# A change to a kernel

A Trainium2 kernel in raw Bass. Each change is traced through the code before it is run; then its result is given, and at the end why.

## The inputs

From the reference program:

~~~python
D_MODEL = 1024
BATCH = 1
SEQ = 1024
DEPTH = 1
DEC_BATCH = 8
DEC_SEQ = 8
PAST_LEN = 256
PAGE_SIZE = 128
HEAD_DIM = 64
N_HEADS = D_MODEL // HEAD_DIM
H_A = (3 * N_HEADS) // 8
G_B = N_HEADS // 4
H_C = N_HEADS - H_A - G_B
W_A = H_A * HEAD_DIM
W_B = G_B * HEAD_DIM
W_C = H_C * HEAD_DIM
MIX_WIDTH = W_A + W_B + W_C
GDN_CONV = 4
GDN_CHUNK = 64
CHUNK = 128
FOX_QBLOCK = 128
D_FF = 2816
FFN_CONV = 3
N_IN = 4 * W_A + 2 * H_A + 2 * W_B + 3 * W_C + H_C
EPS = 1e-6
NEG_INF = -1e30
kernel_name = 'hymba_gdn_gmlp_fox_convffn_step'
~~~

The reference program's inputs, by name, type and shape:

~~~text
x_prompt: float32 [1, 1024, 1024]
x_sample: float32 [8, 8, 1024]
state_gdn_conv: float32 [1, 8, 3, 1152]
state_gdn_S: float32 [1, 8, 6, 64, 64]
cache_fox_k: float32 [1, 20, 128, 6, 64]
cache_fox_v: float32 [1, 20, 128, 6, 64]
cache_fox_logf: float32 [1, 20, 128, 6]
state_ffn_conv: float32 [1, 8, 2, 5632]
page_table: int32 [8, 2]
c_prompt: float32 [1, 1024]
c_sample: float32 [8, 1024]
w_ada: float32 [1, 1024, 6144]
b_ada: float32 [1, 6144]
g_pre_mix: float32 [1, 1024]
g_post_mix: float32 [1, 1024]
g_pre_ffn: float32 [1, 1024]
g_post_ffn: float32 [1, 1024]
w_in: float32 [1, 1024, 3218]
w_out: float32 [1, 1024, 1024]
gdn_conv_w: float32 [1, 4, 1152]
gdn_A_log: float32 [1, 6]
gdn_dt_bias: float32 [1, 6]
gdn_norm_g: float32 [1, 64]
chunk_ln_g: float32 [1, 256]
chunk_ln_b: float32 [1, 256]
chunk_w_s: float32 [1, 4, 128, 128]
chunk_b_s: float32 [1, 4, 128]
fox_f_bias: float32 [1, 6]
w_up: float32 [1, 1024, 5632]
ffn_conv_w: float32 [1, 3, 5632]
w_down: float32 [1, 2816, 1024]
~~~

## The kernel

This version passes the check below. Parts that the changes do not touch are left out, as marked.

~~~python
from contextlib import ExitStack
import concourse.bass as bass
import numpy as np
from concourse import mybir
F32 = mybir.dt.float32
BF16 = mybir.dt.bfloat16
F32R = mybir.dt.float32r
I32 = mybir.dt.int32
ACT = mybir.ActivationFunctionType
ALU = mybir.AluOpType
AX = mybir.AxisListType
P = 128
D = 1024
KD = D // P
SEQ = 1024
NT = SEQ // P
NBATCH = 8
SSEQ = 8
NSAMP = NBATCH * SSEQ
TOK = SEQ + NSAMP
HD = 64
H_A, G_B, H_C = 6, 4, 6
W_A, W_B, W_C = H_A * HD, G_B * HD, H_C * HD
PAIRS = H_A // 2
# ... lines 25 to 31 left out
EPS = 1e-6
# ... lines 33 to 49 left out
C_ROW48 = C_PAIR + PAIRS * P
C_CAUS = C_ROW48 + H_C * SSEQ
# ... lines 52 to 58 stand in the diff
    i, j = np.arange(P)[:, None], np.arange(P)[None, :]
    c[:, C_ID:C_ID + P] = i == j
# ... lines 61 to 71 left out
    for h in range(H_C):
        for q in range(SSEQ):
            r = h * SSEQ + q
            caus = np.full((NBATCH, NBATCH, SSEQ), NEG, np.float32)
            for b in range(NBATCH):
                caus[b, b, :q + 1] = 0
            c[r, C_CAUS:C_CAUS + NBATCH * NSAMP] = caus.reshape(-1)
            c[r, C_OWN + h * HD:C_OWN + (h + 1) * HD] = 1
# ... lines 80 to 85 stand in the diff
    r[:H_A, 0:SEQ:P] = 0
    r[:, SEQ::SSEQ] = 0
    r[H_A:, 0] = 0
    return r
class Chain:
    def __init__(self, eng, sem, base=0):
        self.eng, self.sem, self.base, self.n = eng, sem, base, 0
    def link(self, ins, K=None):
        self.n += 1
        ins.then_inc(self.sem, 1)
        if K:
            wait_apart(self.eng, K, (self.sem, self.base + self.n))
        else:
            self.eng.wait_ge(self.sem, self.base + self.n)
def wait_apart(eng, K, *waits):
    waits = [(sem, n if isinstance(n, int) else eng.snap(eng.to_reg(n))) for sem, n in waits]
    eng.wait_ge(K.cst_in, 32)
    for sem, n in waits:
        eng.wait_ge(sem, n)
def after(eng, sem, n):
    if not (isinstance(n, int) and n <= 0):
        eng.wait_ge(sem, n)
# ... lines 108 to 119 left out
def flat(ap):
    return ap.rearrange("p a n -> p (a n)")
class Kernel:
    pass
def modulation(nc, ctx, K):
    with ExitStack() as own:
        sem = stage_semaphores(nc, own)
        sb = lambda n, s, d=F32: own.enter_context(nc.sbuf_tensor(n, s, d))
# ... lines 128 to 143 left out
        def _(sp):
# ... lines 145 to 150 left out
            sp.dma_start(K.cst[:], K.cst_d).then_inc(K.cst_in, 16)
# ... lines 152 to 193 left out
        def _(act):
            act.wait_ge(c_in, 16)
            act.activation(csT[:], cT[:], ACT.Silu).then_inc(c_silu, 1)
            def evict(g, k, first):
# ... lines 198 to 201 left out
                act.activation(mr[:, k], ps[k][0:NSEQ, :], ACT.Copy).then_inc(mod_out, 1)
# ... lines 203 to 239 left out
def token_projection(nc, ctx, K):
    with ExitStack() as own:
        sem = stage_semaphores(nc, own)
        sb = lambda n, s, d=F32: own.enter_context(nc.sbuf_tensor(n, s, d))
# ... lines 244 to 247 left out
        ss = sb("tp_ss", [P, 2, 4])
        mhalf = sb("tp_mhalf", [P, 1])
# ... lines 250 to 264 left out
        sumsq, ms_set, r_set, xn_set, x_turned = sem("sumsq"), sem("ms_set"), sem("r_set"), sem("xn_set"), sem("x_turned")
# ... lines 266 to 310 left out
        def _(pool):
# ... lines 312 to 317 left out
            def stage(t, k, rows):
                wait_apart(pool, K, (sumsq, t + 1))
                pool.tensor_scalar(ss[0:rows, k, 1:2], ss[0:rows, k, 0:1], 1.0 / D, EPS, ALU.mult, ALU.add).then_inc(ms_set, 1)
                pool.wait_ge(ms_set, t + 1)
                pool.tensor_tensor(ss[0:rows, k, 2:3], ss[0:rows, k, 1:2], mhalf[0:rows], ALU.pow).then_inc(r_set, 1)
# ... lines 323 to 335 left out
        def _(act):
            def stage(t, k, rows):
                act.wait_ge(x_in[k], 8 * (t - k) + 16)
                act.activation(junk[0:rows], xt[0:rows, k], ACT.Square, accum_out=ss[0:rows, k, 0:1]).then_inc(sumsq, 1)
                act.wait_ge(r_set, t + 1)
                act.activation(xt[0:rows, k], xt[0:rows, k], ACT.Copy, scale=ss[0:rows, k, 2:3]).then_inc(xn_set, 1)
# ... lines 342 to 355 left out
        def _(dve):
            def stage(t, k, rows):
                dve.wait_ge(x_turned, t + 1)
                after(dve, vc_mm, t - 1)
                after(dve, h_copied, t - 1)
                made = gain_shift(dve, K, 0, psX, hs[:, k], rows)
                if rows == P:
                    made[0].then_inc(h_set, 1)
                else:
                    chain = Chain(dve, h_chain)
                    half = len(made) // 2
                    for n, (o, a, b, op) in enumerate(made):
                        ins = dve.tensor_tensor(o, a, b, op)
                        if n == half - 1:
                            chain.link(ins)
                    ins.then_inc(h_set, 1)
# ... lines 372 to 395 left out
        def _(pe):
            def stage(t, k, rows):
                pe.wait_ge(xn_set, t + 1)
                after(pe, h_set, t)
                for kk in range(KD):
                    last = pe.transpose(psX[:, kk, 0:rows], xt[0:rows, k, kk * P:(kk + 1) * P],
                                        K.ident[0:rows, 0:rows])
                last.then_inc(x_turned, 1)
# ... lines 404 to 431 left out
        sb = lambda n, s, d=F32: own.enter_context(nc.sbuf_tensor(n, s, d))
# ... lines 433 to 479 left out
            def tile(i, slot, turn):
                pe.wait_ge(w_in[slot], 4 * (i - slot) + 16)
                after(pe, fm_out, i - 1)
                for kk in range(KD):
                    for n, (c, w) in enumerate(((0, 512), (512, 512), (SEQ, NSAMP))):
                        last = pe.matmul(ps[turn][:, n, 0:w], wf[:, slot, kk, :], K.hT[:, kk, c:c + w],
                                         start=(kk == 0), stop=(kk == KD - 1))
                last.then_inc(fm_mm, 1)
# ... lines 488 to 512 left out
            def tile(i, k):
                after(pool, conv_set, i - 1)
                pool.tensor_copy(zs[:, k, :, 0:TAPS_A - 1], prev[:, bass.ds(i, 1)].rearrange("p a b n -> p (a b) n"))\
                    .then_inc(halo_set, 1)
                pool.wait_ge(fm_out, i + 1)
                pool.tensor_copy(flat(pst[:, bass.ds(i, 1)]), zp[:, k, SEQ:SEQ + TAPS_A - 1]).then_inc(st_copied, 1)
                pool.tensor_copy(sst[:, bass.ds(i, 1)].rearrange("p a b n -> p (a b) n"), zs[:, k, :, SSEQ:])\
                    .then_inc(st_copied, 1)
# ... lines 521 to 629 left out
def forgetting_attention(nc, ctx, K):
    with ExitStack() as own:
        sem = stage_semaphores(nc, own)
        sb = lambda n, s, d=F32: own.enter_context(nc.sbuf_tensor(n, s, d))
# ... lines 634 to 637 left out
        sel = sb("fa_sel", [H_C, 2, P])
# ... lines 639 to 648 left out
        staged, nb_mm, nb_set, s_mm, p_set = (sem("fa_" + n) for n in "staged nb_mm nb_set s_mm p_set".split())
        max_set, t_mm, near_set, far_set, pv_mm, o_set, ot_mm, ot_set = (
# ... lines 651 to 654 left out
        def _(pool):
            def stage(j):
                after(pool, s_mm, j * U)
                pool.tensor_copy(sel[:], K.cst[0:H_C, bass.ds(j * 2 * P + C_HEAD, 2 * P)].rearrange("p (a n) -> p a n", a=2))
                pool.tensor_copy(qs[:], flat(K.qkc[:, bass.ds(j, 1), 0:SEQ]))
                pool.tensor_copy(ks[:], flat(K.qkc[:, bass.ds(j + PAIRS, 1), 0:SEQ])).then_inc(staged, 1)
# ... lines 661 to 783 left out
def cached_attention(nc, ctx, K):
    with ExitStack() as own:
        sem = stage_semaphores(nc, own)
        sb = lambda n, s, d=F32: own.enter_context(nc.sbuf_tensor(n, s, d))
# ... lines 788 to 831 left out
        def _(pool):
# ... lines 833 to 835 left out
            def stage(b, k):
                after(pool, ca_s, b)
                after(pool, ca_p, b)
                for e in range(2):
                    r = slice(e * HD, (e + 1) * HD)
                    for j in range(PAIRS):
                        h = 2 * j + e
                        last = pool.tensor_copy(qb[r, k, j, h * SSEQ:(h + 1) * SSEQ],
                                                K.qkc[r, j, bass.ds(b * SSEQ + SEQ, SSEQ)])
                    last.then_inc(halves, 1)
                    pool.wait_ge(halves, 2 * b + e + 1)
                pool.tensor_copy(mk[:, k, PAST:KEYS], K.cst[0:R, bass.ds(b * NSAMP + C_CAUS, NSAMP)]).then_inc(q_set, 1)
# ... lines 848 to 892 left out
        def _(act):
            with act.Fori(0, NBATCH // 2) as i:
# ... lines 895 to 898 left out
                for k in range(2):
# ... lines 900 to 903 left out
                    act.activation(pt[0:NSAMP, k, NPAGE, :], psT[k][0:NSAMP, NPAGE * R:3 * R], ACT.Copy).then_inc(ca_pt, 1)
# ... lines 905 to 911 left out
        def _(dve):
            dve.memset(one[:], 1.0).then_inc(clear_d, 1)
            dve.wait_ge(clear_d, 1)
            with dve.Fori(0, NBATCH // 2) as i:
# ... lines 916 to 934 left out
                for k in range(2):
# ... lines 936 to 938 left out
                    dve.tensor_tensor(om[:, k], psV[k][0:R, 0:W_C], K.cst[0:R, C_OWN:C_OWN + W_C], ALU.mult).then_inc(ca_om, 1)
def delta_rule(nc, ctx, K):
    with ExitStack() as own:
        sem = stage_semaphores(nc, own)
        sb = lambda n, s, d=F32: own.enter_context(nc.sbuf_tensor(n, s, d))
# ... lines 944 to 953 stand in the diff
        ex = sb("dr_ex", [P, H, P])
        lt = sb("dr_lt", [P, H, P])
        at = sb("dr_at", [P, H, P])
        ot = sb("dr_ot", [P, 2, H, P])
        T = sb("dr_T", [P, H, P])
        TT = sb("dr_TT", [P, H, P])
# ... lines 960 to 965 stand in the diff
        S0 = sb("dr_S0", [P, PAIRS, NBATCH, HD])
        pick = sb("dr_pick", [NSAMP, 2, NBATCH, HD])
        sel = sb("dr_selv", [NSAMP, 2, H, HD])
        A = [own.enter_context(nc.psum_tensor(f"dr_A{g}", [P, 512], F32)) for g in range(2)]
# ... lines 970 to 990 stand in the diff
            sp.wait_ge(s_set, NT + 1)
            sp.dma_start(K.p_S, S[:]).then_inc(s_out, 16)
            sp.wait_ge(s_set, NT + H + 1)
            sp.dma_start(K.s_S, S0[:]).then_inc(s_out, 16)
# ... lines 995 to 1029 stand in the diff
                        pool.wait_ge(x_mm, 2 * (LV - 1) * t + max(1, 2 * (l - 2)))
                    mask = K.cst[0:n, C_LVL + l * P:C_LVL + l * P + n].unsqueeze(1).broadcast_to([n, H, n])
                    pool.tensor_tensor(ot[0:n, l % 2, :, 0:n], lt[0:n, :, 0:n], mask, ALU.mult).then_inc(ot_set, 1)
                    if l == 1:
# ... lines 1034 to 1051 stand in the diff
                        last = pe.transpose(bank[0:n, j * P:(j + 1) * P], stg[:, PAIRS * i + j, 0:n], K.ident)
                    last.then_inc(qkv_turned, 1)
                for h in range(H):
                    last = pe.matmul(M[h % 2][0:n, (h // 2) * n:(h // 2 + 1) * n],
                                     K.cst[0:H, C_HEAD + h * P:C_HEAD + h * P + n], K.gr[:, bass.ds(t * P, n)],
                                     start=True, stop=True)
                last.then_inc(gcb_mm, 1)
                for i, (src, bank, s, v) in enumerate(((qk[0:n, 0], B[1], qk_set, t + 1), (qk[0:n, 1], C[0], qk_set, t + 1),
                                                       (kx[0:n, 0], C[1], kb_set, 2 * t + 1), (kx[0:n, 1], B[0], kb_set, 2 * t + 2))):
                    pe.wait_ge(s, v)
                    if i == 3:
                        pe.wait_ge(vb_set, t + 1)
# ... lines 1064 to 1066 left out
                    last.then_inc(tr_mm, 1)
                pe.wait_ge(tra_set, 2 * t + 2)
                pe.wait_ge(trd_set, 2 * t + 1)
                pe.wait_ge(dd_set, t + 1)
                for dst, rhs in ((A, 2), (M, 0)):
                    for g in range(2):
                        for x in range(G3):
                            h = 2 * x + g
                            r = slice((h % 2) * HD, (h % 2 + 1) * HD)
# ... lines 1076 to 1081 stand in the diff
                        last = pe.transpose(A[g][0:n, x * n:(x + 1) * n], ot[0:n, 0, 2 * x + g, 0:n], K.ident[0:n, 0:n])
                    last.then_inc(t1_mm, 1)
                X0 = 2 * (LV - 1) * t
                for l in range(1, nl):
                    pe.wait_ge(ot_set, LV * t + l + 1)
                    for g in range(2):
                        pe.wait_ge(t_set, 2 * LV * t + 2 * l + g - 1)
                        for x in range(G3):
                            h = 2 * x + g
# ... lines 1091 to 1096 stand in the diff
                            h = 2 * x + g
                            c = slice(x * n, (x + 1) * n)
                            if l < nl - 1:
                                pe.matmul(B[g][0:n, c], TT[0:n, h, 0:n], X[0:n, h, 0:n], start=True, stop=True)
                            last = pe.matmul(C[g][0:n, c], X[0:n, h, 0:n], TT[0:n, h, 0:n], start=True, stop=True)
                        last.then_inc(y_mm, 1)
            def weights(t, n, nl):
                pe.wait_ge(t_set, 2 * LV * t + 2 * nl)
                pe.wait_ge(kx_set, t + 1)
                pe.wait_ge(ata_set, t + 1)
                for h in range(H):
                    r = slice((h % 2) * HD, (h % 2 + 1) * HD)
# ... lines 1109 to 1126 stand in the diff
                    r = slice((h % 2) * HD, (h % 2 + 1) * HD)
                    c = slice((h // 2) * HD, (h // 2 + 1) * HD)
                    bank = (M[1], B[0])[h % 2]
                    pe.matmul(bank[:, c], TT[:, h, :], kx[:, 4, h, :], start=True, stop=False)
                    last = pe.matmul(bank[:, c], wT[r, h // 2, :], S[r, h // 2, :], start=False, stop=True)
                last.then_inc(vn_mm, 1)
                pe.wait_ge(vn_set, t + 1)
                pe.wait_ge(at_set, t + 1)
                pe.wait_ge(trd_set, 2 * t + 2)
                for h in range(H):
                    r = slice((h % 2) * HD, (h % 2 + 1) * HD)
                    c = slice((h // 2) * HD, (h // 2 + 1) * HD)
                    pe.matmul(A[h % 2][:, c], tr[r, 3, h // 2, :], S[r, h // 2, :], start=True, stop=False)
                    last = pe.matmul(A[h % 2][:, c], at[:, h, :], vn[:, h, :], start=False, stop=True)
                last.then_inc(o_mm, 1)
                for h in range(H):
                    r = slice((h % 2) * HD, (h % 2 + 1) * HD)
# ... lines 1144 to 1150 stand in the diff
            for h in range(H):
                last = pe.matmul(M[1][0:n, h * HD:(h + 1) * HD], TT[0:n, h, 0:n], kx[0:n, 4, h, :], start=True, stop=True)
            last.then_inc(vn_mm, 1)
            pe.wait_ge(w_set, t + 1)
            pe.wait_ge(trd_set, 2 * t + 2)
            pe.wait_ge(s0_in, 16)
            banks = (B[0], B[1])
            for m in range(2 * H):
                h, src = m % H, (wT[:] if m < H else tr[:, 3])
# ... lines 1160 to 1164 left out
            pe.wait_ge(vn_set, t + 1)
            pe.wait_ge(at_set, t + 1)
            for h in range(H):
                last = pe.matmul(A[0][0:n, h * HD:(h + 1) * HD], at[0:n, h, 0:n], vn[0:n, h, :], start=True, stop=True)
            last.then_inc(o_mm, 1)
            for h in range(H):
                r = slice((h % 2) * HD, (h % 2 + 1) * HD)
                pe.wait_ge(own_set, 2 * H + h + 1)
                if h >= 2:
# ... lines 1174 to 1193 stand in the diff
                        act.wait_ge(x_mm, X0 + 2 * (l - 1) + g + 1)
                        act.activation(X[0:n, g::2, 0:n], heads(A[g][0:n, 0:G3 * n], n), ACT.Copy)\
                            .then_inc(x_set, 1)
# ... lines 1197 to 1245 stand in the diff
                        .then_inc(trd_set, 1)
                dve.wait_ge(e_set, t + 1)
                for g in range(2):
                    hs = slice(g, H, 2)
                    dve.wait_ge(lt_mm, 4 * t + g + 1)
                    dve.tensor_tensor(lt[0:n, hs, 0:n], heads(A[g][0:n, 0:G3 * n], n), ex[0:n, hs, 0:n], ALU.mult)\
                        .then_inc(lt_set, 1)
                for g in range(2):
                    hs = slice(g, H, 2)
                    dve.wait_ge(lt_mm, 4 * t + g + 3)
                    ins = dve.tensor_tensor(at[0:n, hs, 0:n], heads(M[g][0:n, 0:G3 * n], n), ex[0:n, hs, 0:n], ALU.mult)
                ins.then_inc(ata_set, 1)
                dve.wait_ge(ot_set, LV * t + 1)
                eye = K.ident[0:n, 0:n].unsqueeze(1)
                chain.link(dve.tensor_tensor(TT[0:n, :, 0:n], eye.broadcast_to([n, H, n]), ot[0:n, 0, :, 0:n], ALU.subtract))
                for g in range(2):
                    hs = slice(g, H, 2)
                    dve.wait_ge(t1_mm, 2 * t + g + 1)
                    dve.tensor_tensor(T[0:n, hs, 0:n], eye.broadcast_to([n, G3, n]), heads(A[g][0:n, 0:G3 * n], n),
                                      ALU.subtract).then_inc(t_set, 1)
                X0 = 2 * (LV - 1) * t
                for l in range(1, nl):
                    for g in range(2):
                        hs = slice(g, H, 2)
                        dve.wait_ge(y_mm, X0 + 2 * (l - 1) + g + 1)
                        if l < nl - 1:
                            dve.tensor_tensor(T[0:n, hs, 0:n], T[0:n, hs, 0:n], heads(B[g][0:n, 0:G3 * n], n), ALU.subtract)
# ... lines 1273 to 1298 stand in the diff
            banks = (B[0], B[1])
            own_chain = Chain(dve, own_chain_s)
            for m in range(2 * H):
                dve.wait_ge(own_mm, m + 1)
                own_chain.link(dve.tensor_tensor(pick[:, m % 2], banks[m % 2][0:n, :].rearrange("p (b v) -> p b v", b=NBATCH),
# ... lines 1304 to 1307 left out
            dve.wait_ge(vn_mm, t + 1)
            dve.tensor_tensor(vn[0:n], M[1][0:n, 0:W_A].rearrange("p (h d) -> p h d", h=H), sel[:, 0], ALU.add)\
                .then_inc(vn_set, 1)
            dve.wait_ge(vn_set, t + 1)
            for h in range(H):
                r = slice((h % 2) * HD, (h % 2 + 1) * HD)
                if h >= 2:
                    dve.wait_ge(s_mm, NT + h - 1)
                dve.tensor_tensor(pick[:, h % 2], vn[0:n, h, :].unsqueeze(1).broadcast_to([n, NBATCH, HD]), blk, ALU.mult)\
                    .then_inc(own_set, 1)
                gl = K.gl[r, h // 2, 8:16].unsqueeze(2).broadcast_to([HD, NBATCH, HD])
                own_chain.link(dve.tensor_tensor(S0[r, h // 2], S0[r, h // 2], gl, ALU.mult))
                dve.wait_ge(s_mm, NT + h + 1)
# ... lines 1321 to 1329 stand in the diff
        sb = lambda n, s, d=F32: own.enter_context(nc.sbuf_tensor(n, s, d))
        wo = sb("op_w", [P, KD, D])
# ... lines 1332 to 1337 left out
        ss = sb("op_ss", [P, 2, 8])
        mhalf = sb("op_mhalf", [P, 1])
# ... lines 1340 to 1358 left out
        def _(sp):
            sp.dma_start(wo[:], K.w_out_d).then_inc(w_in, 16)
            sp.dma_start(gp[:], K.gpost_d[0:1].broadcast_to([P, D])).then_inc(g_in, 16)
            sp.dma_start(gg[:, 0], K.scr[0:1, 2 * D:3 * D].broadcast_to([P, D])).then_inc(g_in, 16)
# ... lines 1363 to 1370 left out
        def _(pool):
            pool.memset(mhalf[:], -0.5).then_inc(half_set, 1)
            pool.wait_ge(half_set, 1)
            def stage(t, k, rows):
                after(pool, mm, t - 1)
                pool.tensor_copy(ms[:, k, :, 0:rows], K.hT[:, :, bass.ds(t * P, rows)]).then_inc(staged, 1)
# ... lines 1377 to 1410 left out
        def _(pe):
            pe.wait_ge(w_in, 16)
            def gemm(t, k, rows):
                pe.wait_ge(staged, t + 1)
# ... lines 1415 to 1437 left out
        def _(act):
            def step(t, k, rows):
                act.wait_ge(mm, t + 1)
                act.activation(junk[0:rows], psO[k][0:rows, :], ACT.Square, accum_out=ss[0:rows, k, 0:1]).then_inc(sq_set, 1)
                act.wait_ge(x1_set, t + 1)
                act.activation(junk[0:rows], x1[0:rows, k], ACT.Square, accum_out=ss[0:rows, k, 4:5]).then_inc(sq1_set, 1)
# ... lines 1444 to 1463 left out
        def _(dve):
# ... lines 1465 to 1479 left out
            def h2(t, k, rows):
# ... lines 1481 to 1485 left out
                else:
                    chain = Chain(dve, h2_chain)
                    for n, (o, a, b, op) in enumerate(made):
                        ins = dve.tensor_tensor(o, a, b, op)
# ... lines 1490 to 1502 left out
def ffn_up(nc, ctx, K, yT):
    with ExitStack() as own:
        sem = stage_semaphores(nc, own)
        sb = lambda n, s, d=F32: own.enter_context(nc.sbuf_tensor(n, s, d))
# ... lines 1507 to 1519 left out
        w_hi_set, w_lo_set, small_in, mm, out, halo, chain_s, gelu_set, y_set, zero_set, st_out = (sem("fu_" + n) for n in (
# ... lines 1521 to 1546 left out
            def tile(i, slot):
                pe.wait_ge(w_hi_set, i + 1)
                pe.wait_ge(w_lo_set, i + 1)
                after(pe, out, i - 1)
                for kk in range(KD):
                    for m, (w, h) in enumerate(((w_hi, K.h_hi), (w_hi, K.h_lo), (w_lo, K.h_hi))):
                        for n in range(3):
                            size = min(THIRD, TOK - n * THIRD)
                            last = pe.matmul(ps[slot][:, n, 0:size], w[:, slot, kk, :], h[:, kk, n * THIRD:n * THIRD + size],
                                             start=(kk == 0 and m == 0), stop=(kk == KD - 1 and m == 2))
                last.then_inc(mm, 1)
# ... lines 1558 to 1567 left out
            def tile(i, k):
                after(pool, conv_set, i)
                pool.tensor_copy(zs[:, k, :, 0:TAPS_F - 1], prev[:, bass.ds(i, 1)].rearrange("p a b n -> p (a b) n"))\
                    .then_inc(halo, 1)
                pool.wait_ge(halo, i + 1)
                pool.wait_ge(out, i + 1)
                pool.tensor_copy(flat(pst[:, bass.ds(i, 1)]), zp[:, k, SEQ:SEQ + TAPS_F - 1]).then_inc(copied, 1)
                pool.tensor_copy(prev[:, bass.ds(i, 1)].rearrange("p a b n -> p (a b) n"), zs[:, k, :, SSEQ:])\
                    .then_inc(copied, 1)
# ... lines 1577 to 1650 left out
def ffn_down(nc, ctx, K, yT):
    with ExitStack() as own:
        sem = stage_semaphores(nc, own)
        sb = lambda n, s, d=F32: own.enter_context(nc.sbuf_tensor(n, s, d))
# ... lines 1655 to 1665 left out
        ss = sb("fd_ss", [P, 2, 4])
        mhalf = sb("fd_mhalf", [P, 1])
# ... lines 1668 to 1671 left out
        (g_in, x_in, w_hi_set, y_hi_set, lo_set, mm, acc, sq_set, r_chain, r_set, out_chain, out_set, gg_set, half_set) = (
            sem("fd_" + n) for n in "g_in x_in w_hi_set y_hi_set lo_set mm acc sq_set r_chain r_set out_chain out_set gg_set half_set".split())
# ... lines 1674 to 1713 left out
        def _(pool):
# ... lines 1715 to 1720 left out
            def finish(p, n, rows):
                t = TP * p + n
                k = t % 2
                pool.wait_ge(sq_set, t + 1)
                pool.tensor_scalar(ss[0:rows, k, 1:2], ss[0:rows, k, 0:1], 1.0 / D, EPS, ALU.mult, ALU.add)\
                    .then_inc(r_chain, 1)
                pool.wait_ge(r_chain, t + 1)
                pool.tensor_tensor(ss[0:rows, k, 2:3], ss[0:rows, k, 1:2], mhalf[0:rows], ALU.pow).then_inc(r_set, 1)
# ... lines 1729 to 1756 left out
        def _(act):
# ... lines 1758 to 1761 left out
            def finish(p, n, rows):
                t = TP * p + n
                if n < TP - 1:
                    act.wait_ge(acc, (TP - 1) * p + n + 1)
                else:
                    act.wait_ge(mm, KF * (p + 1))
                after(act, sq_set, t)
                after(act, out_chain, t - 1)
                act.activation(junk[0:rows], ps[n][0:rows, :], ACT.Square, accum_out=ss[0:rows, t % 2, 0:1])\
                    .then_inc(sq_set, 1)
                if t:
                    store(act, t - 1)
# ... lines 1774 to 1778 left out
        def _(dve):
# ... lines 1780 to 1790 left out
            def finish(p, n, rows):
                t = TP * p + n
                k = t % 2
                dve.wait_ge(r_set, t + 1)
                after(dve, y_out[k], 16 * (t // 2))
                dve.scalar_tensor_tensor(yo[0:rows, k], ps[n][0:rows, :], ss[0:rows, k, 2:3], gg[0:rows, 0 if t < NT else 1],
                                         ALU.mult, ALU.mult).then_inc(out_chain, 1)
                dve.wait_ge(out_chain, t + 1)
                dve.wait_ge(x_in, 16 * (t // TP + 1) * TP)
                dve.tensor_tensor(yo[0:rows, k], yo[0:rows, k], x1[0:rows, n], ALU.add).then_inc(out_set, 1)
            slices(dve, part, finish)
def build(nc, A, O):
    K = Kernel()
    with ExitStack() as ctx:
        sb = lambda stack, n, s, d=F32, side="left": stack.enter_context(nc.sbuf_tensor(n, s, d, side=side))
        sem = lambda n: ctx.enter_context(nc.semaphore(n))
        K.x, K.cT, K.w_ada, K.b_ada, K.cst_d, K.gpre_d = A["x"], A["cT"], A["w_ada"], A["b_ada"], A["cst"], A["gpre"]
        K.w_tm_d, K.gn_d, K.lng_d, K.lnb_d, K.wsT_d, K.wsT8_d, K.bs_d = (A[n] for n in "w_tm gn lng lnb wsT wsT8 bs".split())
        K.w_fm_d, K.gprev_d, K.gconv_d, K.bias_d, K.reset_d = (A[n] for n in "w_fm gprev gconv bias reset".split())
        K.page_table, K.ckT, K.cv, K.clf, K.s0_d = (A[n] for n in "page_table ckT cv clf s0".split())
        K.w_out_d, K.gpost_d, K.w_up_d, K.fprev_d, K.fconv_d, K.w_down_d = (
            A[n] for n in "w_out gpost w_up fprev fconv w_down".split())
        K.y, K.v_out, K.chunk_v, K.p_gconv, K.s_gconv, K.k_out, K.logf_out, K.p_S, K.s_S, K.p_fconv, K.s_fconv = (
            O[n] for n in "y v chunk_v p_gconv s_gconv k logf p_S s_S p_fconv s_fconv".split())
        K.scr = nc.dram_tensor("scr_mod", (NSEQ, 6 * D), F32).ap()
        K.scr_x = nc.dram_tensor("scr_x1", (TOK, D), F32).ap()
        K.cst_in, K.w_tm_in = sem("cst_in"), sem("w_tm_in")
        with ExitStack() as mixer, ExitStack() as up:
            K.cst = sb(mixer, "cst", [P, C_END], side="right")
# ... lines 1820 to 1822 left out
            K.hT = sb(mixer, "hT", [P, KD, TOK], side="right")
# ... lines 1824 to 1826 left out
                K.tok = sb(mix, "tok", [P, NT + 1, W_A + W_B])
# ... lines 1828 to 1832 left out
                K.qkv = sb(mix, "qkv", [P, FT_A, TOK])
                K.rows = sb(mix, "rows", [P, TOK])
                K.gr = sb(mix, "gr", [H_A, TOK])
                K.tm = sb(mix, "tm", [P, NT + 1, 4, H_A])
                K.ec = sb(mix, "ec", [P, 2, NT + 1, H_A])
# ... lines 1838 to 1858 left out
def kernel(**inputs):
# ... lines 1860 to 1866 left out
    qkv_a, beta, decay, gate, uv, qc, kc, vc, forget = (w_in[:, o[i]:o[i + 1]] for i in range(9))
# ... lines 1868 to 1878 left out
    before = lambda s: np.ascontiguousarray(s.reshape(*s.shape[:2], -1, P).transpose(3, 2, 0, 1))
# ... lines 1880 to 1904 left out
    A, O, feed = {}, {}, {}
    for name, v in arrays.items():
        v = np.ascontiguousarray(v)
        feed[f"in_{name}"] = v
        A[name] = nc.dram_tensor(f"in_{name}", v.shape, mybir.dt.from_np(v.dtype), kind="ExternalInput").ap()
    for name, shape in OUTS.items():
        O[name] = nc.dram_tensor(f"out_{name}", shape, F32, kind="ExternalOutput").ap()
# ... lines 1912 to 1931 left out
~~~

## The check

Each version is built for the chip and then run in the instruction-level simulator with its race detector on. The run must end, and the outputs must be finite and agree with the reference within bounds. A version can fail by a data race, a semaphore race, a deadlock, NaN or inf, wrong values, a read of memory that it has not written, or a refusal by the build. The simulator fills memory that was never written with NaN and refuses most reads of bytes that still belong to an earlier tile. The race detector takes semaphore waits and drains, with what follows from them, as order. Queue order serves between TensorE's matmuls and transposes, except in the row-tile case below; on another engine it does not order a compute instruction's write after an earlier compute instruction's read, whatever the distance. It also counts as data races, when nothing orders them, two engines on one PSUM bank and 32-partition quadrant, reads included; two matmuls from different row tiles of one tiling mode into one bank and quadrant; and two Pool instructions in which different Q7 cores both read or both write the same 16 partitions, the cores being counted from each operand's start partition. A wait on an engine's compute instruction covers its earlier compute instructions. Most reads of SBUF or PSUM bytes last written under another tensor's name are refused, padding included.

## Change 1, to the kernel above

~~~diff
--- before.py
+++ after.py
@@ -52,7 +52,8 @@
 C_OWN = C_CAUS + NBATCH * NSAMP
 C_PICK = C_OWN + W_C
 C_BLK = C_PICK + SSEQ
-C_END = C_BLK + NBATCH
+C_HALF = C_BLK + NBATCH
+C_END = C_HALF + 2
 def constants():
     c = np.zeros((P, C_END), np.float32)
     c[:, C_MASK:C_MASK + P] = np.where(np.arange(P)[None, :] <= np.arange(P)[:, None], 0.0, NEG)
@@ -80,6 +81,7 @@
             c[r, C_PICK + q] = 1
     for t in range(NSAMP):
         c[t, C_BLK + t // SSEQ] = 1
+    c[0:HD, C_HALF] = c[HD:P, C_HALF + 1] = 1
     return c
 def reset_rows():
     r = np.ones((2 * H_A, TOK), np.float32)
@@ -944,10 +946,11 @@
         H, G3 = H_A, 3
         stg = sb("dr_stg", [P, FT_A, P])
         obs = sb("dr_obs", [P, W_B])
-        sm = sb("dr_sm", [P, 5, H])
-        sq = sb("dr_sq", [P, 2, H, HD])
-        ss = sb("dr_ss", [P, 3, 2 * H])
-        mhalf = sb("dr_mhalf", [P, 2 * H])
+        nexp = sb("dr_nexp", [P, NT + 1, H])
+        rn = sb("dr_rn", [P, NT + 1, 2, H])
+        sq = sb("dr_sq", [P, H, HD])
+        ss = sb("dr_ss", [P, 3, H])
+        mhalf = sb("dr_mhalf", [P, (NT + 1) * 2 * H])
         qk = sb("dr_qk", [P, 2, H, HD])
         kx = sb("dr_kx", [P, 5, H, HD])
         tr = sb("dr_tr", [P, 4, PAIRS, P])
@@ -960,6 +963,7 @@
         X = sb("dr_X", [P, H, P])
         wT = sb("dr_wT", [P, PAIRS, P])
         vn = sb("dr_vn", [P, H, HD])
+        osb = sb("dr_o", [P, H, HD])
         oo = sb("dr_oo", [P, H, HD])
         S = sb("dr_S", [P, PAIRS, HD])
         S2 = sb("dr_S2", [P, PAIRS, HD])
@@ -970,21 +974,24 @@
         B = [own.enter_context(nc.psum_tensor(f"dr_B{g}", [P, 512], F32)) for g in range(2)]
         C = [own.enter_context(nc.psum_tensor(f"dr_C{g}", [P, 512], F32)) for g in range(2)]
         M = [own.enter_context(nc.psum_tensor(f"dr_M{g}", [P, 512], F32)) for g in range(2)]
-        (g_staged, sq_set, ss_set, ms_set, rn_set, vb_set, qk_set, kb_set, kx_set, gcb_mm, dd_set, e_set, tr_mm,
+        (g_staged, o_staged, nsq_set, nsq_mm, n_chain, rn_set, nexp_set, vb_set, qk_set, kb_set, kx_set, gcb_mm, dd_set, e_set, tr_mm,
          tra_set, trd_set, lt_mm, lt_set, ata_set, at_set, ot_set, t1_mm, x_mm, x_set, y_mm, t_set, w_mm, w_set, vn_mm, vn_set,
-         o_mm, s_mm, osq_set, oms_set, orn_set, chain_s, own_chain_s, scaled, gr_set, init, s0_in,
+         o_mm, o_out, s_mm, osq_set, oms_set, orn_set, chain_s, own_chain_s, scaled, gr_set, init, s0_in,
          own_mm, own_set, s_out) = (sem("dr_" + n) for n in (
-             "staged sq_set ss_set ms_set rn_set vb_set qk_set kb_set kx_set gcb_mm dd_set e_set tr_mm tra_set "
-             "trd_set lt_mm lt_set ata_set at_set ot_set t1_mm x_mm x_set y_mm t_set w_mm w_set vn_mm vn_set o_mm s_mm "
+             "staged o_staged nsq_set nsq_mm n_chain rn_set nexp_set vb_set qk_set kb_set kx_set gcb_mm dd_set e_set tr_mm tra_set "
+             "trd_set lt_mm lt_set ata_set at_set ot_set t1_mm x_mm x_set y_mm t_set w_mm w_set vn_mm vn_set o_mm o_out s_mm "
              "osq_set oms_set orn_set chain own_chain scaled gr_set init s0_in own_mm own_set s_out"
          ).split())
         qkv_turned, s_set, oo_set, ot2_mm, mixed_set = (
             sem("dr_" + n, 1) for n in "qkv_turned s_set oo_set ot2_mm mixed_set".split())
+        HALVES = ((0, NT // 2), (NT // 2, NT + 1))
         LV = LEVELS
         LV8 = 3
         block = own.enter_context(nc.Block())
         def heads(ap, n):
             return ap.rearrange("p (h c) -> p h c", h=G3)
+        def cols(t0, t1):
+            return t0 * P, min(t1 * P, TOK)
         @block.sync
         def _(sp):
             sp.dma_start(S0[:], K.s0_d).then_inc(s0_in, 16)
@@ -995,35 +1002,38 @@
             sp.wait_ge(s_out, 32)
         @block.gpsimd
         def _(pool):
+            def stage(t, n):
+                after(pool, qkv_turned, 3 * t + 1)
+                pool.tensor_copy(stg[:, :, 0:n], K.qkv[:, :, bass.ds(t * P, n)]).then_inc(g_staged, 1)
+            stage(0, P)
             pool.memset(mhalf[:], -0.5)
             pool.memset(S[:], 0.0).then_inc(init, 1)
+            pool.tensor_scalar(nexp[:], K.ec[:, 0], -1.0, None, ALU.mult).then_inc(nexp_set, 1)
             pool.wait_ge(init, 1)
-            def tile(t, n, nl, tri):
-                after(pool, qkv_turned, 3 * t + 1)
-                after(pool, ot2_mm, t + 1)
-                after(pool, oo_set, t + 1)
-                pool.tensor_copy(stg[:, :, 0:n], K.qkv[:, :, bass.ds(t * P, n)])
-                pool.tensor_copy(obs[0:n], flat(K.tok[0:n, bass.ds(t, 1), W_A:W_A + W_B]))
-                pool.tensor_copy(sm[0:n, 0], flat(K.tm[0:n, bass.ds(t, 1), 0, :]))
-                pool.tensor_copy(sm[0:n, 1], flat(K.tm[0:n, bass.ds(t, 1), 1, :]))
-                pool.tensor_copy(sm[0:n, 2], flat(K.ec[0:n, 0, bass.ds(t, 1), :]))
-                pool.tensor_copy(sm[0:n, 3], flat(K.ec[0:n, 1, bass.ds(t, 1), :])).then_inc(g_staged, 1)
-                wait_apart(pool, K, (g_staged, t + 1))
-                pool.tensor_scalar(sm[0:n, 4], sm[0:n, 2], -1.0, None, ALU.mult)
-                wait_apart(pool, K, (ss_set, t + 1))
-                pool.tensor_scalar(ss[0:n, 1], ss[0:n, 0], EPS, None, ALU.add).then_inc(ms_set, 1)
-                pool.wait_ge(ms_set, 2 * t + 1)
-                pool.tensor_tensor(ss[0:n, 2], ss[0:n, 1], mhalf[0:n], ALU.pow).then_inc(ms_set, 1)
-                wait_apart(pool, K, (ms_set, 2 * t + 2))
-                pool.tensor_scalar(ss[0:n, 2, 0:H], ss[0:n, 2, 0:H], HD ** -0.5, None, ALU.mult).then_inc(rn_set, 1)
-                def by(i):
-                    return sm[0:n, i, :].unsqueeze(2).broadcast_to([n, H, HD])
+            pool.wait_ge(n_chain, 1)
+            full, last = rn[:, 0:NT].rearrange("p t a h -> p (t a h)"), rn[0:NSAMP, NT].rearrange("p a h -> p (a h)")
+            pool.tensor_tensor(full, full, mhalf[:, 0:NT * 2 * H], ALU.pow)
+            pool.tensor_tensor(last, last, mhalf[0:NSAMP, 0:2 * H], ALU.pow).then_inc(n_chain, 1)
+            pool.wait_ge(n_chain, 2)
+            pool.tensor_scalar(rn[:, 0:NT, 0], rn[:, 0:NT, 0], HD ** -0.5, None, ALU.mult)
+            pool.tensor_scalar(rn[0:NSAMP, NT, 0], rn[0:NSAMP, NT, 0], HD ** -0.5, None, ALU.mult).then_inc(rn_set, 1)
+            pool.wait_ge(nexp_set, 1)
+            def out_norm(t, n):
+                wait_apart(pool, K, (osq_set, 2 * t + 2))
+                pool.tensor_scalar(ss[0:n, 1], ss[0:n, 0], 1.0 / HD, EPS, ALU.mult, ALU.add).then_inc(oms_set, 1)
+                pool.wait_ge(oms_set, t + 1)
+                pool.tensor_tensor(ss[0:n, 2], ss[0:n, 1], mhalf[0:n, 0:H], ALU.pow).then_inc(orn_set, 1)
+            def tile(t, n, nl, tri, before=True, staged=0):
+                def by(ap):
+                    return flat(ap).unsqueeze(2).broadcast_to([n, H, HD])
                 pool.wait_ge(qk_set, t + 1)
-                pool.tensor_tensor(kx[0:n, 0], qk[0:n, 1], by(0), ALU.mult).then_inc(kb_set, 1)
-                pool.tensor_tensor(kx[0:n, 1], qk[0:n, 0], by(2), ALU.mult).then_inc(kb_set, 1)
+                pool.tensor_tensor(kx[0:n, 0], qk[0:n, 1], by(K.tm[0:n, bass.ds(t, 1), 0, :]), ALU.mult).then_inc(kb_set, 1)
+                pool.tensor_tensor(kx[0:n, 1], qk[0:n, 0], by(K.ec[0:n, 0, bass.ds(t, 1), :]), ALU.mult).then_inc(kb_set, 1)
+                if before:
+                    out_norm(t - 1, P)
                 pool.wait_ge(kb_set, 2 * t + 2)
-                pool.tensor_tensor(kx[0:n, 2], kx[0:n, 0], by(4), ALU.mult)
-                pool.tensor_tensor(kx[0:n, 3], qk[0:n, 1], by(3), ALU.mult).then_inc(kx_set, 1)
+                pool.tensor_tensor(kx[0:n, 2], kx[0:n, 0], by(nexp[0:n, bass.ds(t, 1), :]), ALU.mult)
+                pool.tensor_tensor(kx[0:n, 3], qk[0:n, 1], by(K.ec[0:n, 1, bass.ds(t, 1), :]), ALU.mult).then_inc(kx_set, 1)
                 pool.wait_ge(lt_set, 2 * t + 2)
                 for l in range(nl):
                     if l >= 2:
@@ -1034,18 +1044,42 @@
                         pool.wait_ge(ata_set, t + 1)
                         pool.tensor_tensor(at[0:n, :, 0:n], at[0:n, :, 0:n], tri.unsqueeze(1).broadcast_to([n, H, n]), ALU.mult)\
                             .then_inc(at_set, 1)
-                wait_apart(pool, K, (osq_set, 2 * t + 2))
-                pool.tensor_scalar(ss[0:n, 1, 0:H], ss[0:n, 0, 0:H], 1.0 / HD, EPS, ALU.mult, ALU.add).then_inc(oms_set, 1)
-                pool.wait_ge(oms_set, t + 1)
-                pool.tensor_tensor(ss[0:n, 2, 0:H], ss[0:n, 1, 0:H], mhalf[0:n, 0:H], ALU.pow).then_inc(orn_set, 1)
-            with pool.Fori(0, NT) as t:
-                tile(t, P, LV, K.tri)
+                if staged:
+                    stage(t + 1, staged)
+                pool.wait_ge(ot2_mm, t + 1)
+                pool.tensor_copy(obs[0:n], flat(K.tok[0:n, bass.ds(t, 1), W_A:W_A + W_B])).then_inc(o_staged, 1)
+            tile(0, P, LV, K.tri, before=False, staged=P)
+            with pool.Fori(1, NT - 1) as t:
+                tile(t, P, LV, K.tri, staged=P)
+            tile(NT - 1, P, LV, K.tri, staged=NSAMP)
             tile(NT, NSAMP, LV8, K.tri8)
+            out_norm(NT, NSAMP)
         @block.tensor
         def _(pe):
-            def intra(t, n, nl):
+            def finish(t, n, now):
+                pe.wait_ge(oo_set, t + 2)
+                pe.wait_ge(o_staged, t + 1)
+                pe.wait_ge(tra_set, 2 * now + 1)
+                pe.wait_ge(trd_set, 2 * now + 2)
+                o = oo[0:n].rearrange("p h d -> p (h d)")
+                for j in range(PAIRS):
+                    last = pe.transpose(B[0][:, j * n:(j + 1) * n], o[:, j * P:(j + 1) * P], K.ident[0:n, 0:n])
+                for j in range(2):
+                    last = pe.transpose(B[1][:, j * n:(j + 1) * n], obs[0:n, j * P:(j + 1) * P], K.ident[0:n, 0:n])
+                last.then_inc(ot2_mm, 1)
+            for m in range(12):
+                f, (t0, t1) = m // 2, HALVES[m % 2]
+                pe.wait_ge(nsq_set, m + 1)
+                for t in range(t0, t1):
+                    n = P if t < NT else NSAMP
+                    last = pe.matmul(A[0][0:n, (t * 6 + f) * 2:(t * 6 + f) * 2 + 2],
+                                     flat((T, TT)[m % 2])[:, (t - t0) * P:(t - t0) * P + n], K.cst[:, C_HALF:C_HALF + 2],
+                                     start=True, stop=True)
+                last.then_inc(nsq_mm, 1)
+            pe.wait_ge(n_chain, 1)
+            def intra(t, n, nl, before=True):
                 pe.wait_ge(g_staged, t + 1)
-                pe.wait_ge(mixed_set, 2 * t + 1)
+                after(pe, o_out, t)
                 pe.wait_ge(s_set, t + 1)
                 for i, bank in enumerate((A[0], A[1], B[0])):
                     for j in range(PAIRS):
@@ -1076,6 +1110,8 @@
                             last = pe.matmul(dst[g][0:n, x * n:(x + 1) * n], tr[r, 1, h // 2, 0:n], tr[r, rhs, h // 2, 0:n],
                                              start=True, stop=True)
                         last.then_inc(lt_mm, 1)
+                if before:
+                    finish(t - 1, P, t)
                 pe.wait_ge(ot_set, LV * t + 1)
                 for g in range(2):
                     for x in range(G3):
@@ -1091,6 +1127,8 @@
                             last = pe.matmul(A[g][0:n, x * n:(x + 1) * n], ot[0:n, l % 2, h, 0:n], T[0:n, h, 0:n],
                                              start=True, stop=True)
                         last.then_inc(x_mm, 1)
+                    if l == 1 and before:
+                        pe.wait_ge(mixed_set, 2 * t + 1)
                     for g in range(2):
                         pe.wait_ge(x_set, X0 + 2 * (l - 1) + g + 1)
                         for x in range(G3):
@@ -1109,18 +1147,10 @@
                     last = pe.matmul(M[0][r, (h // 2) * n:(h // 2 + 1) * n], kx[0:n, 2, h, :], TT[0:n, h, 0:n],
                                      start=True, stop=True)
                 last.then_inc(w_mm, 1)
-            def finish(t, n):
-                pe.wait_ge(oo_set, t + 2)
-                o = oo[0:n].rearrange("p h d -> p (h d)")
-                for j in range(PAIRS):
-                    last = pe.transpose(B[0][:, j * n:(j + 1) * n], o[:, j * P:(j + 1) * P], K.ident[0:n, 0:n])
-                for j in range(2):
-                    last = pe.transpose(B[1][:, j * n:(j + 1) * n], obs[0:n, j * P:(j + 1) * P], K.ident[0:n, 0:n])
-                last.then_inc(ot2_mm, 1)
             pe.wait_ge(gr_set, 1)
             pe.wait_ge(init, 1)
-            with pe.Fori(0, NT) as t:
-                intra(t, P, LV)
+            def tile(t, before=True):
+                intra(t, P, LV, before)
                 weights(t, P, LV)
                 pe.wait_ge(w_set, t + 1)
                 for h in range(H):
@@ -1144,7 +1174,9 @@
                     last = pe.matmul(C[0][r, (h // 2) * HD:(h // 2 + 1) * HD], kx[:, 3, h, :], vn[:, h, :],
                                      start=True, stop=True)
                 last.then_inc(s_mm, 1)
-                finish(t, P)
+            tile(0, False)
+            with pe.Fori(1, NT) as t:
+                tile(t)
             t, n = NT, NSAMP
             intra(t, n, LV8)
             weights(t, n, LV8)
@@ -1174,20 +1206,28 @@
                     pe.wait_ge(s_set, NT + h)
                 pe.matmul(C[h % 2][r, :], kx[0:n, 3, h, :], pick[:, h % 2].rearrange("p b v -> p (b v)"),
                           start=True, stop=True).then_inc(s_mm, 1)
-            finish(t, n)
+            finish(t, n, t)
         @block.scalar
         def _(act):
-            def tile(t, n, nl):
-                for i in range(2):
-                    act.wait_ge(qkv_turned, 3 * t + i + 2)
-                    last = act.activation(sq[0:n, i].rearrange("p h d -> p (h d)"), A[i][0:n, 0:W_A], ACT.Square)
-                last.then_inc(sq_set, 1)
+            for m in range(12):
+                c0, c1 = cols(*HALVES[m % 2])
+                after(act, nsq_mm, m - 1)
+                act.activation(flat((T, TT)[m % 2])[:, 0:c1 - c0], K.qkv[:, m // 2, c0:c1], ACT.Square).then_inc(nsq_set, 1)
+            def finish(t, n):
+                act.wait_ge(ot2_mm, t + 2)
+                act.activation(K.hT[:, 0:3, bass.ds(t * P, n)], B[0][:, 0:3 * n].rearrange("p (j c) -> p j c", j=3), ACT.Copy)\
+                    .then_inc(mixed_set, 1)
+                act.activation(K.hT[:, 3:5, bass.ds(t * P, n)], B[1][:, 0:2 * n].rearrange("p (j c) -> p j c", j=2), ACT.Copy)\
+                    .then_inc(mixed_set, 1)
+            def tile(t, n, nl, before=True):
                 act.wait_ge(dd_set, t + 1)
                 act.activation(ex[0:n, :, 0:n], ex[0:n, :, 0:n], ACT.Exp).then_inc(e_set, 1)
                 for i, bank in ((0, B[1]), (2, C[1])):
                     act.wait_ge(tr_mm, 4 * t + i + 1)
                     act.activation(tr[:, i, :, 0:n], bank[:, 0:PAIRS * n].rearrange("p (j c) -> p j c", j=PAIRS), ACT.Copy)\
                         .then_inc(tra_set, 1)
+                if before:
+                    finish(t - 1, P)
                 X0 = 2 * (LV - 1) * t
                 for l in range(1, nl):
                     for g in range(2):
@@ -1197,49 +1237,61 @@
                 act.wait_ge(w_mm, t + 1)
                 act.activation(wT[:, :, 0:n], M[0][:, 0:PAIRS * n].rearrange("p (j c) -> p j c", j=PAIRS), ACT.Copy)\
                     .then_inc(w_set, 1)
-            def finish(t, n):
-                act.wait_ge(ot2_mm, t + 2)
-                act.activation(K.hT[:, 0:3, bass.ds(t * P, n)], B[0][:, 0:3 * n].rearrange("p (j c) -> p j c", j=3), ACT.Copy)\
-                    .then_inc(mixed_set, 1)
-                act.activation(K.hT[:, 3:5, bass.ds(t * P, n)], B[1][:, 0:2 * n].rearrange("p (j c) -> p j c", j=2), ACT.Copy)\
-                    .then_inc(mixed_set, 1)
-            with act.Fori(0, NT) as t:
-                tile(t, P, LV)
+            def chunk(t, before=True):
+                tile(t, P, LV, before)
                 act.wait_ge(vn_mm, t + 1)
                 for g, bank in enumerate((M[1], B[0])):
                     last = act.activation(vn[:, g::2, :], heads(bank[:, 0:G3 * HD], P), ACT.Copy)
                 last.then_inc(vn_set, 1)
                 act.wait_ge(o_mm, t + 1)
+                after(act, oo_set, t + 1)
                 for g in range(2):
-                    last = act.activation(sq[:, 0, g::2, :], heads(A[g][:, 0:G3 * HD], P), ACT.Square)
-                last.then_inc(osq_set, 1)
-                finish(t, P)
+                    last = act.activation(osb[:, g::2, :], heads(A[g][:, 0:G3 * HD], P), ACT.Copy)
+                last.then_inc(o_out, 1)
+                act.wait_ge(o_out, t + 1)
+                act.activation(sq[:], osb[:], ACT.Square).then_inc(osq_set, 1)
+            chunk(0, False)
+            with act.Fori(1, NT) as t:
+                chunk(t)
             tile(NT, NSAMP, LV8)
             act.wait_ge(scaled, 1)
-            act.activation(sq[0:NSAMP, 0], oo[0:NSAMP], ACT.Square).then_inc(osq_set, 1)
+            act.activation(sq[0:NSAMP], osb[0:NSAMP], ACT.Square).then_inc(osq_set, 1)
             finish(NT, NSAMP)
         @block.vector
         def _(dve):
             dve.tensor_copy(K.gr[:], K.rows[32:32 + H, :]).then_inc(gr_set, 1)
-            def intra(t, n, nl):
+            dve.wait_ge(nsq_mm, 12)
+            full, last = rn[:, 0:NT].rearrange("p t a h -> p (t a h)"), rn[0:NSAMP, NT].rearrange("p a h -> p (a h)")
+            dve.tensor_scalar(full, A[0][:, 0:NT * 2 * H], EPS, None, ALU.add)
+            dve.tensor_scalar(last, A[0][0:NSAMP, NT * 2 * H:(NT + 1) * 2 * H], EPS, None, ALU.add).then_inc(n_chain, 1)
+            dve.wait_ge(rn_set, 1)
+            def sums(t, n):
+                dve.wait_ge(osq_set, 2 * t + 1)
+                dve.tensor_reduce(ss[0:n, 0], sq[0:n], AX.X, ALU.add).then_inc(osq_set, 1)
+            def finish(t, n, chain):
+                dve.wait_ge(orn_set, t + 1)
+                dve.wait_ge(ot2_mm, t + 1)
+                chain.link(dve.tensor_tensor(oo[0:n], osb[0:n], ss[0:n, 2].unsqueeze(2).broadcast_to([n, H, HD]), ALU.mult))
+                dve.tensor_tensor(oo[0:n].rearrange("p h d -> p (h d)"), oo[0:n].rearrange("p h d -> p (h d)"),
+                                  flat(K.tok[0:n, bass.ds(t, 1), 0:W_A]), ALU.mult).then_inc(oo_set, 1)
+            def intra(t, n, nl, before=True):
                 chain = Chain(dve, chain_s, 4 * t)
-                dve.wait_ge(sq_set, t + 1)
-                dve.tensor_reduce(ss[0:n, 0], sq[0:n].rearrange("p a h d -> p (a h) d"), AX.X, ALU.add).then_inc(ss_set, 1)
                 dve.wait_ge(qkv_turned, 3 * t + 4)
-                dve.wait_ge(g_staged, t + 1)
-                dve.tensor_tensor(kx[0:n, 4], B[0][0:n, 0:W_A].rearrange("p (h d) -> p h d", h=H),
-                                  sm[0:n, 0, :].unsqueeze(2).broadcast_to([n, H, HD]), ALU.mult).then_inc(vb_set, 1)
-                dve.wait_ge(rn_set, t + 1)
                 for i in range(2):
-                    r = ss[0:n, 2, i * H:(i + 1) * H].unsqueeze(2).broadcast_to([n, H, HD])
+                    r = rn[0:n, bass.ds(t, 1), i, :].rearrange("p a h -> p (a h)").unsqueeze(2).broadcast_to([n, H, HD])
                     last = dve.tensor_tensor(qk[0:n, i], A[i][0:n, 0:W_A].rearrange("p (h d) -> p h d", h=H), r, ALU.mult)
                 last.then_inc(qk_set, 1)
+                beta = flat(K.tm[0:n, bass.ds(t, 1), 0, :]).unsqueeze(2).broadcast_to([n, H, HD])
+                dve.tensor_tensor(kx[0:n, 4], B[0][0:n, 0:W_A].rearrange("p (h d) -> p h d", h=H), beta, ALU.mult)\
+                    .then_inc(vb_set, 1)
                 dve.wait_ge(gcb_mm, t + 1)
                 for g in range(2):
-                    gc = sm[0:n, 1, g::2].unsqueeze(2).broadcast_to([n, G3, n])
+                    gc = flat(K.tm[0:n, bass.ds(t, 1), 1, :])[:, g::2].unsqueeze(2).broadcast_to([n, G3, n])
                     ins = dve.tensor_tensor(ex[0:n, g::2, 0:n], heads(M[g][0:n, 0:G3 * n], n), gc, ALU.subtract)
                 chain.link(ins)
                 dve.tensor_scalar(ex[0:n, :, 0:n], ex[0:n, :, 0:n], 0.0, None, ALU.min).then_inc(dd_set, 1)
+                if before:
+                    finish(t - 1, P, chain)
                 for i, bank in ((1, C[0]), (3, B[0])):
                     dve.wait_ge(tr_mm, 4 * t + i + 1)
                     dve.tensor_copy(tr[:, i, :, 0:n], bank[:, 0:PAIRS * n].rearrange("p (j c) -> p j c", j=PAIRS))\
@@ -1273,26 +1325,19 @@
                         dve.tensor_tensor(TT[0:n, hs, 0:n], TT[0:n, hs, 0:n], heads(C[g][0:n, 0:G3 * n], n), ALU.subtract)\
                             .then_inc(t_set, 1)
                 return chain
-            def finish(t, n, chain, src):
-                dve.wait_ge(osq_set, 2 * t + 1)
-                dve.tensor_reduce(ss[0:n, 0, 0:H], sq[0:n, 0], AX.X, ALU.add).then_inc(osq_set, 1)
-                dve.wait_ge(orn_set, t + 1)
-                for g, x in enumerate(src):
-                    r = ss[0:n, 2, g:H:2].unsqueeze(2).broadcast_to([n, G3, HD])
-                    ins = dve.tensor_tensor(oo[0:n, g::2, :], x, r, ALU.mult)
-                chain.link(ins)
-                dve.tensor_tensor(oo[0:n].rearrange("p h d -> p (h d)"), oo[0:n].rearrange("p h d -> p (h d)"),
-                                  flat(K.tok[0:n, bass.ds(t, 1), 0:W_A]), ALU.mult).then_inc(oo_set, 1)
             dve.wait_ge(init, 1)
-            with dve.Fori(0, NT) as t:
-                chain = intra(t, P, LV)
+            def tile(t, before=True):
+                chain = intra(t, P, LV, before)
                 gl = K.gl[:, :, bass.ds(t, 1)].broadcast_to([P, PAIRS, HD])
                 chain.link(dve.tensor_tensor(S2[:], S[:], gl, ALU.mult))
                 dve.wait_ge(o_mm, t + 1)
                 dve.wait_ge(s_mm, t + 1)
                 dve.tensor_tensor(S[:], S2[:], C[0][:, 0:PAIRS * HD].rearrange("p (j v) -> p j v", j=PAIRS), ALU.add)\
                     .then_inc(s_set, 1)
-                finish(t, P, chain, [heads(A[g][:, 0:G3 * HD], P) for g in range(2)])
+                sums(t, P)
+            tile(0, False)
+            with dve.Fori(1, NT) as t:
+                tile(t)
             t, n = NT, NSAMP
             intra(t, n, LV8)
             blk = K.cst[0:n, C_BLK:C_BLK + NBATCH].unsqueeze(2).broadcast_to([n, NBATCH, HD])
@@ -1321,9 +1366,10 @@
                 dve.tensor_tensor(S0[r, h // 2], S0[r, h // 2], C[h % 2][r, :].rearrange("p (b v) -> p b v", b=NBATCH), ALU.add)\
                     .then_inc(s_set, 1)
             dve.wait_ge(o_mm, t + 1)
-            dve.tensor_tensor(oo[0:n], A[0][0:n, 0:W_A].rearrange("p (h d) -> p h d", h=H), sel[:, 1], ALU.add)\
+            dve.tensor_tensor(osb[0:n], A[0][0:n, 0:W_A].rearrange("p (h d) -> p h d", h=H), sel[:, 1], ALU.add)\
                 .then_inc(scaled, 1)
-            finish(t, n, own_chain, [oo[0:n, g::2, :] for g in range(2)])
+            sums(t, n)
+            finish(t, n, own_chain)
 def output_projection(nc, ctx, K):
     with ExitStack() as own:
         sem = stage_semaphores(nc, own)
~~~

### Trace

1. The hunks in order.
 - Constants: two columns, `C_HALF`, are added, with ones for rows 0–63 and rows 64–127.
 - Buffers: `sm` is removed; `nexp`, `rn` and `osb` are added; `sq`, `ss` and `mhalf` are reshaped.
 - Semaphores: `o_staged, nsq_set, nsq_mm, n_chain, nexp_set, o_out` are added; `sq_set, ss_set, ms_set` are removed.
 - Pool: staging moves one tile ahead, norms are computed once in a prologue, and `out_norm` runs one tile late.
 - PE: 12 norm matmul groups are added, and `finish` moves into the next tile.
 - ACT: a prologue of squares into `T`/`TT`, the late `finish`, and a copy to `osb`.
 - DVE: prologue norms, `sums`, late `finish`.

2. Name counts. The Python tuple reads g_staged, o_staged, nsq_set, nsq_mm, n_chain, rn_set, nexp_set, vb_set and so on; the string has "staged o_staged nsq_set nsq_mm n_chain rn_set nexp_set vb_set", then "o_mm o_out s_mm". The order matches. The five semaphores of the next tuple are created with a second argument 1, which fits use as `qkv_turned >= 3t+1` and `oo_set >= t+2`: they start at 1.

3. Norm prologue. ACT for m=0 squares `qkv[:,0,0:512]` into flat `T` (768 columns); m=1 covers 512..1088, 576 columns, into `TT`. It fits. m=2 calls `after(act, nsq_mm, 1)`, so m=0's matmuls have read `T`. PE waits `nsq_set >= m+1`. The outputs are columns (t*6+f)*2, width 2, in `A[0]`; the maximum is (8*6+5)*2+2=108. Each matmul has `start=True, stop=True`. `first_mm` clears bits, not data, and no group accumulates, so earlier columns remain. K=128, so one row tile.

4. Layout of rn: column t*12+f*2+e. f=0..2 are q pairs and f=3..5 k pairs, so a=f//3 and h=2*(f%3)+e. This agrees with `rn[t,a,h]` if qkv tiles 0–2 are q and 3–5 k; PE transposes `stg[:, PAIRS*i+j]`, i=0 into `A[0]`=q. Agreed. DVE reads `A[0][:, 0:96]` after `nsq_mm >= 12`, adding EPS. The last tile reads only 64 rows, columns 96:108, written by `A[0][0:n]` with n=64. Good.

5. Pool prologue. `mhalf` and `S` memsets precede `init` and Pool waits on it. Pool waits `n_chain 1`, then pow in place for `full` and `last`. Do two Pool instructions share partitions between different cores? Both start at partition 0, so the same cores. The in-place elementwise operation is on itself. Then `n_chain 2`; scale; `rn_set`. DVE waits `rn_set 1`, covering both scalings. `n_chain` has increments from DVE (1) and Pool (2): can a wait for 1 be met by Pool's increment? Pool's is issued after its own wait for 1, so no. PE waits `n_chain >= 1` before reusing `A[0]`. `init`'s waiters in DVE sit after `rn_set`.

6. Is `rn` slicing legal? `rn[:,0:NT,0]` is a [P,8,6] pattern. `nexp` reads `K.ec[:, 0]`, shape [P,9,6], all 128 partitions including t=8. Are rows 64–127 of `ec` at NT written? The `K.ec` fill is in left-out lines. The previous code read `K.ec[0:n, 0, t]` with n=64 at the last tile only. This is a widened read: `pool.tensor_scalar(nexp[:], K.ec[:, 0], -1.0, ...)` takes `ec[64:128, 0, 8, :]`. `ec` is declared in `build` as `[P, 2, NT + 1, H_A]`, filled in a stage left out. If that fill is per tile by rows, those bytes are NaN or refused; if it is one `Exp` over a whole tile, they are written. `K.tm` likewise has NT+1 slots. The author handles rn's last tile with a separate `[0:NSAMP]` access, which shows awareness of the last tile, but not for `nexp`. The deciding lines are left out. The result in rows 64–127 of `nexp` at t=8 is never read, since `by(nexp[0:n,...])` uses n=64.

7. Also wider than before: does `K.qkv[:, f, 512:1088]` have every column written? TOK=1088 and `stg` read 64 columns at t=8, so yes.

8. Staging. `stage(0)` waits `qkv_turned>=1`, satisfied by the initial 1. `stage(t+1)` waits 3t+4, all three transposes of tile t. It is called inside tile t, late. PE's `g_staged >= t+1` is met. In the loop, t=1..6 stage 2..7; NT-1 stages 8 with n=64. Good.

9. Late finish, PE order for now=t: `intra` transposes qkv, computes gcb, does four tr transposes, then lt matmuls, then `finish(t-1)`. `finish` needs `oo_set >= t+1`, `o_staged >= t`, tra 2t+1, trd 2t+2. DVE does `finish(t-1)` before the trd copies; its `orn_set >= t` comes from Pool's `out_norm(t-1)`, after `kb_set` issue and on `osq_set >= 2t`. `osq_set` per tile: ACT +1, DVE `sums` +1; both precede tile t. DVE needs `ot2_mm >= t` with initial value 1, unmet by PE's finish of t-1 itself: value before is 1+(t-1)=t. Good, no cycle. But is the initial value the offset of `ot2_mm`? It is in that list, yes. `trd_set >= 2t+2` is DVE's second copy, of `B[0]`, waiting `tr_mm 4t+4`, which PE issued earlier. No cycle.

10. PSUM banks in `finish`: `B[0]` is free by trd 2t+2; `B[1]` by tra 2t+1, ACT's i=0 copy. Then ACT's `finish` waits `ot2_mm >= t+1` (t-1+2) and copies to hT. PE's X-loop writes B only after `mixed_set >= 2t+1` (1+2t), met by both copies of finish t-1. This gate is `l == 1 and before`, ahead of the B matmuls. For tile 0 there is no finish. `B[0]` as vn bank and the qkv transpose bank: the qkv transposes at t+1 write `B[0]` after `s_set >= t+1`; ACT's vn copy from `B[0]` precedes vn_set, which PE awaited. Good.

11. A-bank reuse: `after(pe, o_out, t)` protects A's ACT copy before the next transposes. At t=0 it may be a no-op, covered by `n_chain`. DVE's kx4 read of `B[0]` now follows qk; PE's i=3 waits `vb_set`. C[0] s output, read by DVE, is guarded by `s_set`. At the end, `finish(NT, n, t)` uses `ot2_mm >= NT+1` and trd 2*8+2, tra 17. `B[0]`/`B[1]` in the sample path are read by DVE at `own_set`; PE's h loop awaits `own_set >= 2H+h+1`, later than those reads.

12. `obs`: Pool rewrites it in tile t after `ot2_mm >= t+1`, meaning finish(t-1) was done. PE reads at `o_staged >= t+1`. Good. The last tile waits `ot2_mm>=9`, produced by finish(7) in intra(8). Good.

13. `osb`: ACT writes at t after `oo_set >= t+1`, i.e. DVE's finish t-1 done. `sq`: ACT rewrites after DVE reduced t-1; order comes through `oo_set` since `sums(t-1)` precedes it on DVE. `ss[0]`: DVE rewrites in `sums(t)`; Pool's read at `out_norm(t-1)` is covered by orn. `ss[2]`: Pool's write of t versus DVE's read in finish(t-1): Pool awaited osq 2t+2, later on DVE. In the sample part, DVE's `osb` write and ACT's square are joined by `scaled`; `sums` waits osq 17. `chain_s` counts: base 4t; links are dd, oo, TT and S2, four as before; tile 0 has only three: dd, TT, S2. Then tile 1 takes base 4, while the semaphore stands at 3. Its first link waits 4+1=5 though the value reaches 4. DVE waits on itself forever. Could a hidden line add a fourth in tile 0? Old links: dd, TT, S2, and finish's oo, totalling 4 with base 4t, so the left-out lines held none.

14. Forecast: tile 0 skips `finish`, giving three `chain_s` increments. The first link of tile 1 waits for 5 with 4 reached, on every schedule, so DVE stalls and everything behind it stalls. The wide `nexp` read could refuse earlier, but rests on unseen lines. Deadlock is ranked first.

Verdict before the run: it deadlocks (chance of passing: 6 in 100).

### Result

The version deadlocked.

~~~text
DeadlockException: Deadlock detected!
simulate(): machine quiescent with 10 timeline(s) still parked — deadlock:
  Core 0: DVE waits for an instruction of its own.
  The program has branches, so an instruction said to be still to come may never run.
  Core 0: DVE is stuck at I-5160 (TensorScalarPtr, kernel.py:1292): dr_chain (Sem139) is 4 and must be >= 5. DVE I-5148 (TensorTensor, kernel.py:1290) adds 1 on each pass of its loop, and DVE is stuck in that loop at I-5160; 6 more instructions would add to it.
  Core 0: ACT is stuck at I-4914 (Activation, kernel.py:1224): dr_dd_set (Sem114) is 1 and must be >= 2. DVE I-5160 (TensorScalarPtr, kernel.py:1292) would add 1, but DVE is stuck at it; 1 more instruction would add to it.
  Core 0: PL is stuck at I-3921 (TensorTensor, kernel.py:1042): dr_lt_set (Sem120) is 2 and must be >= 4. DVE I-5184 (TensorTensor, kernel.py:1303) would add 1, but comes 10 instructions after I-5160, where DVE is stuck; 3 more instructions would add to it.
  Core 0: SP is stuck at I-3826 (DMACopy, kernel.py:999): dr_s_set (Sem149) is 2 and must be >= 9. DVE I-5272 (TensorTensor, kernel.py:1335) would 
~~~

## Trying a fix

Step 13 found it: `dr_chain` at 4, short of 5, holds DVE at I-5160 in tile 1; the other printed stalls follow, and the message is cut in SP's. The change's `tile(0, False)` makes three links, so later bases must be 4t − 1, set where `Chain` is built.

~~~diff
--- before.py
+++ after.py
@@ -1276,5 +1276,5 @@
                                   flat(K.tok[0:n, bass.ds(t, 1), 0:W_A]), ALU.mult).then_inc(oo_set, 1)
             def intra(t, n, nl, before=True):
-                chain = Chain(dve, chain_s, 4 * t)
+                chain = Chain(dve, chain_s, 4 * t - 1 if before else 0)
                 dve.wait_ge(qkv_turned, 3 * t + 4)
                 for i in range(2):
~~~

Tile 0 ends at 3. Tile 1 then starts from base 3 and its four links reach 7, the base of tile 2; tile 8 starts from 31, and its finish of tile 7 uses the same chain. Each wait again counts exactly its own link. Counts of `ot2_mm`, `oo_set` and `mixed_set` agree on the printed lines. The main risk is a race or wrong value in later tiles, which the deadlock hid. Chance of passing: 85 in 100.

The patched version passed the check.

The pass confirms that the base is the whole fault that the check sees: no second fault showed behind the deadlock. The patch cures it, adds no order and gives nothing up; the late `finish` stays. The other hunks were tested only together, and the patched version was not run on a chip. No other `Chain` in the printed lines takes a base that depends on the tile, so none needs the same mend.

## Why change 1 failed

`Chain.link` increments the semaphore and then waits for `self.base + self.n`, so the base must equal the number of all earlier increments. Before the change, `finish` linked its `oo` product in the same tile, so tile 0 supplied four like the rest and `4 * t` held. By the code a chip would hang too: no printed line lets another engine increment `chain_s`.

The trace in hindsight. Step 13 decided it, and the runs bear it out.

Step 10 is off by one in "the qkv transposes at t+1 write `B[0]` after `s_set >= t+1`": `pe.wait_ge(s_set, t + 1)` evaluated in that tile asks for t+2. Step 11 is false in "`finish(NT, n, t)` uses `ot2_mm >= NT+1`": PE's `finish` waits for `oo_set` at 10 and increments `ot2_mm`; DVE's `finish` waits for it.

Step 6's doubt about rows 64–127 of `ec` rested on left-out lines. The patched version keeps that `nexp` read, so the check does not refuse it. Step 11's claim about the sample banks also leans on left-out lines.

To carry over. When a change alters how many links any loop trip makes, as by moving one into the next trip so that the first trip skips it, recount the links made before each trip against the base given to `Chain`, trip 0 and trip 1 by number.
